# A change to a kernel

A Trainium2 kernel in Tile. Each change is traced through the code before it is run; then its result is given, and at the end why.

## The inputs

From the reference program:

~~~python
D_MODEL = 1024
BATCH = 1
SEQ = 512
DEPTH = 1
GRID_W = 64
CTX_LEN = 256
SSD_HEAD_DIM = 64
SSD_INNER = D_MODEL
SSD_HEADS = SSD_INNER // SSD_HEAD_DIM
SSD_GROUPS = 4
SSD_STATE = 128
SSD_CHUNK = 128
D_CONV = 5
SSD_NORM_EPS = 1e-5
XBC_W = SSD_INNER + 2 * SSD_GROUPS * SSD_STATE
POOL_W = D_MODEL // 2
POOL_WINDOWS = (2, 4, 8, 16)
POOL_GROUPS = len(POOL_WINDOWS)
POOL_GW = POOL_W // POOL_GROUPS
GMLP_W = D_MODEL // 2
GMLP_GROUPS = 4
GMLP_GW = GMLP_W // GMLP_GROUPS
GMLP_CHUNK = 128
LN_EPS = 1e-5
N_BRANCH = 3
MOE_GROUPS = 4
EXPERTS_PER_GROUP = 4
N_EXPERTS = MOE_GROUPS * EXPERTS_PER_GROUP
MOE_TOP_K = 2
D_EXPERT = D_MODEL // 2
RMS_EPS = 1e-6
OFF_Z = 0
OFF_XBC = OFF_Z + SSD_INNER
OFF_DT = OFF_XBC + XBC_W
OFF_POOL = OFF_DT + 2 * SSD_HEADS
OFF_GMLP = OFF_POOL + POOL_W
OFF_GATE = OFF_GMLP + 2 * GMLP_W
PROJ_W = OFF_GATE + N_BRANCH * D_MODEL
kernel_name = 'hybrid_ssd_pool_gmlp_hmoe_dit'
F32 = jnp.float32
~~~

The reference program's inputs, by name, type and shape:

~~~text
x: float32 [1, 512, 1024]
c: float32 [1, 1024]
ctx: float32 [1, 256, 1024]
c_ctx: float32 [1024]
w_mod: float32 [1, 1024, 6144]
b_mod: float32 [1, 6144]
g_norm1: float32 [1, 1024]
g_norm2: float32 [1, 1024]
w_in: float32 [1, 1024, 7712]
conv_w: float32 [1, 5, 2048]
conv_b: float32 [1, 2048]
dt_bias: float32 [1, 2, 16]
a_log: float32 [1, 2, 16]
d_skip: float32 [1, 16]
ssd_norm_g: float32 [1, 1024]
pool_w: float32 [1, 4, 128, 128]
pool_scale: float32 [1, 512]
gmlp_ln_g: float32 [1, 512]
gmlp_ln_b: float32 [1, 512]
gmlp_ws: float32 [1, 4, 128, 128]
gmlp_bs: float32 [1, 4, 128]
w_br_ssd: float32 [1, 1024, 1024]
w_br_pool: float32 [1, 512, 1024]
w_br_gmlp: float32 [1, 512, 1024]
w_o: float32 [1, 1024, 1024]
w_rg: float32 [1, 1024, 4]
b_rg: float32 [1, 4]
w_re: float32 [1, 1024, 16]
b_re: float32 [1, 16]
w_e_in: float32 [1, 16, 1024, 1024]
w_e_out: float32 [1, 16, 512, 1024]
g_final: float32 [1024]
~~~

## The kernel

This version passes the check below. Parts that the changes do not touch are left out, as marked.

~~~python
from contextlib import ExitStack, nullcontext
import concourse.bass as bass
import concourse.tile as tile
from concourse import mybir
from concourse._compat import with_exitstack
FT = mybir.dt.float32
FR = mybir.dt.float32r
BF = mybir.dt.bfloat16
I32 = mybir.dt.int32
AF = mybir.ActivationFunctionType
OP = mybir.AluOpType
PSUM = bass.MemoryType.PSUM
DRAM = bass.MemoryType.DRAM
D = 1024
L = 512
LC = 256
KD = 8
NH = 16
NG = 4
NS = 128
HD = 64
NX = 16
DE = 512
OFF_XBC = 1024
OFF_DT = 3072
OFF_POOL = 3104
OFF_GMLP = 3616
OFF_GATE = 4640
PW = 7712
GW = 64
WINDOWS = (2, 4, 8, 16)
CW = 2 + LC + 2 + L + 2
NOV = 7
def dap(t, off, ap):
    return bass.AP(tensor=t.tensor, offset=t.offset + off, ap=ap)
@with_exitstack
def backbone_kernel(ctx: ExitStack, tc: tile.TileContext, x, c, ctxt, c_ctx, w_mod, b_mod, g_norm1,
# ... lines 38 to 41 left out
    V, S, G, T = nc.vector, nc.scalar, nc.gpsimd, nc.tensor
    def probe(name, t):
        if dbg is not None and name in dbg:
            nc.sync.dma_start(dbg[name], t)
    def pool(name, bufs=1, space=None, side="left"):
        kw = {"space": space} if space else {"reuse_waits": "tile"}
        return tc.tile_pool(name=name, bufs=bufs, **({"side": side} if space is None else {}), **kw)
    cst = ctx.enter_context(pool("cst"))
    drp = ctx.enter_context(pool("drp", space=DRAM))
    eod = drp.tile([2 * L, D], FT)
    rawp = ctx.enter_context(pool("rawp", 4))
    hip = ctx.enter_context(pool("hip", 3))
# ... lines 54 to 56 left out
    tmp = ctx.enter_context(pool("tmp", 3, PSUM))
    small = ctx.enter_context(pool("small", 2))
    def pacc(shape=None):
        return acc.tile(shape or [128, 512], FT, tag="acc", name="pacc")
    def ptmp(shape=None, dt=FT):
        return tmp.tile(shape or [128, 512], dt, tag="tmp", name="ptmp")
    more_hl = []
    nsplit = [0]
    lo_eng = [V]
    def split(raw, n, after=None):
        nsplit[0] += 1
        hp_, lp_ = more_hl if more_hl and nsplit[0] % 4 == 0 else (hip, lop)
        hi = hp_.tile([128, 1024], FR, tag="hi", name="hi")
        lo = lp_.tile([128, 1024], FR, tag="lo", name="lo")
        S.activation(hi[:, :n], raw[:, :n], AF.Copy)
        with tc.issue_after(after.ins) if after else nullcontext():
            lo_eng[0].tensor_tensor(lo[:, :n], raw[:, :n], hi[:, :n].bitcast(FT), op=OP.subtract)
        return hi, lo
    def unit(ap, k, n):
        raw = rawp.tile([128, 1024], FT, tag="raw", name="raw")
        nc.sync.dma_start(raw[:, :k * n].rearrange("p (k n) -> p k n", k=k), ap)
        hi, lo = split(raw, k * n)
        return (hi[:, :k * n].rearrange("p (k n) -> p k n", k=k),
                lo[:, :k * n].rearrange("p (k n) -> p k n", k=k))
    def cols(w, width, k0, k, c0, n):
        return dap(w, k0 * 128 * width + c0, [[width, 128], [128 * width, k], [1, n]])
    def mm3(ps, sh, sl, mh, ml, first, last):
        T.matmul(ps, lhsT=sh, rhs=mh, start=first, stop=False)
        T.matmul(ps, lhsT=sh, rhs=ml, start=False, stop=False)
        T.matmul(ps, lhsT=sl, rhs=mh, start=False, stop=last)
    def rsqrt(outt, ss, n, eps, sl):
        a, y, t = (small.tile([128, 8], FT, tag=f"rs{i}", name=f"rs{i}")[:, sl] for i in range(3))
        V.tensor_scalar(a, ss, 1.0 / n, eps, op0=OP.mult, op1=OP.add)
        S.activation(y, a, AF.Sqrt)
        V.reciprocal(y, y)
        V.tensor_tensor(t, y, y, op=OP.mult)
        V.tensor_tensor(t, t, a, op=OP.mult)
        V.tensor_scalar(t, t, -0.5, 1.5, op0=OP.mult, op1=OP.add)
        V.tensor_tensor(outt, y, t, op=OP.mult)
    def late_rows(stack, rd):
        ap_ = stack.enter_context(pool("lrow"))
        oner = ap_.tile([128, 4], FR)
        V.tensor_copy(oner, ones[:, 0:4])
        def block(b):
            a = ap_.tile([128, D], FT, tag="lacc", name="lacc")
            G.memset(a, 0.0)
            nc.sync.dma_start(a[0:1], dap(b_mod, (2 + b) * D, [[D, 1], [1, D]]))
            for k in range(KD):
                raw = rawp.tile([128, 1024], FT, tag="raw", name="raw")
                nc.sync.dma_start(raw, dap(w_mod, k * 128 * 6144 + (2 + b) * D, [[6144, 128], [1, D]]))
                V.scalar_tensor_tensor(a, raw, sc[:, k:k + 1], a, op0=OP.mult, op1=OP.add)
            hi, lo = split(a, D)
            r = ap_.tile([1, D], FT, name="lr", tag="lr")
            if b == 2:
                gn = ap_.tile([1, D], FT, name="gn2")
                nc.sync.dma_start(gn, dap(g_norm2, 0, [[D, 1], [1, D]]))
            for h in range(2):
                cs = slice(h * 512, (h + 1) * 512)
                pr = ptmp([4, 512])
                T.matmul(pr, lhsT=oner, rhs=hi[:, cs], start=True, stop=False)
                T.matmul(pr, lhsT=oner, rhs=lo[:, cs], start=False, stop=True)
                if b == 2:
                    V.scalar_tensor_tensor(r[:, cs], pr[0:1], 1.0, gn[:, cs], op0=OP.add, op1=OP.mult)
                else:
                    S.activation(r[:, cs], pr[0:1], AF.Copy)
            nc.sync.dma_start(rd[b:b + 1], r)
        return block
    def late_phase(dump):
        mgh, mgl, rowd = dump["mgh"], dump["mgl"], dump["rowd"]
        yp_, hcp = dump["yp_"], dump["hcp"]
        fin = ctx.enter_context(pool("fin"))
        x1 = fin.tile([128, 4, D], FT)
        g2b = fin.tile([128, D], FT)
        more_hl.extend(ctx.enter_context(pool(n)) for n in ("hip2", "lop2"))
        rt = ctx.enter_context(pool("rt"))
        h2d = drp.tile([L, D], FT)
        p6 = ExitStack()
        xp = p6.enter_context(pool("xp2", 2))
        oh = rt.tile([128, 4, 2, 16], FT)
        mb = rt.tile([128, 4, 16], BF)
        rk = rt.tile([128, 4, 16], FT)
        aux = rt.tile([128, 4, 16, 2], FR)
        wsp = rt.tile([128, 4, 16, 2], FR)
        ust = rt.tile([128, 128], BF)
        V.tensor_scalar(ust, jp, 0.0, None, op0=OP.is_gt)
        onb = rt.tile([128, 128], BF)
        V.memset(onb, 1.0)
        thr = rt.tile([128, 4, 4], FT)
# ... lines 145 to 147 left out
        iot = rt.tile([128, 128], FT)
        G.iota(iot, pattern=[[1, 128]], base=-10000, channel_multiplier=0, allow_small_or_imprecise_dtypes=True)
        tb = rt.tile([128, 4, 2], FT)
# ... lines 151 to 154 left out
        off2 = rt.tile([128, 2], FT)
        G.memset(off2[:, 0:1], 1024.0)
        G.memset(off2[:, 1:2], 2048.0)
        V.tensor_copy(aux[:, :, :, 0], tb[:, :, 0:1].to_broadcast([128, 4, 16]))
        g1b = xp.tile([128, D], FT, name="g1b", bufs=1)
        sh2b = xp.tile([128, D], FT, name="sh2b", bufs=1)
        gs2b = xp.tile([128, D], FT, name="gs2b", bufs=1)
        for i, r in enumerate((g1b, sh2b, gs2b, g2b)):
            nc.sync.dma_start(r, dap(rowd, i * D, [[0, 128], [1, D]]))
        mcol = rt.tile([128, 2, KD], FT)
        for i in range(2):
            G.dma_start(mcol[:, i], dap(rowd, (1 + i) * D, [[1, 128], [128, KD]]))
        wrs = rt.tile([128, KD, 20], FT)
# ... lines 168 to 172 left out
        brs = rt.tile([128, 20], FT)
        V.tensor_tensor(brs, pb, brt, op=OP.add)
        s2 = rt.tile([128, 4, 2], FT)
        s3 = rt.tile([128, 4], FT)
        r2 = rt.tile([128, 4], FT)
        lgh = rt.tile([128, 4, 20], FT)
        lg = rt.tile([128, 4, 20], FT)
        h2 = [xp.tile([128, D], FT, name=f"h2{t}", bufs=1) for t in range(4)]
        junk = xp.tile([128, 512], BF, name="junk", bufs=1)
        def evac(t, h, po):
            cs = slice(h * 512, (h + 1) * 512)
            m = h2[t][:, cs]
            V.tensor_tensor(m, po, g1b[:, cs], op=OP.mult)
            V.tensor_tensor(x1[:, t, cs], x1[:, t, cs], m, op=OP.add)
            G.tensor_tensor(m, x1[:, t, cs], gs2b[:, cs], op=OP.mult)
            pt = ptmp([128, 4, 128])
            ht = xp.tile([128, 4, 128], FT, tag="ht", name="ht")
            for k in range(4):
                T.transpose(pt[:, k], x1[:, t, (h * 4 + k) * 128:(h * 4 + k + 1) * 128], ident)
            S.activation(ht, pt, AF.Copy)
            S.activation(junk, x1[:, t, cs], AF.Square, accum_out=s2[:, t, h:h + 1])
            pl = ptmp([128, 20])
            for k in range(4):
                T.matmul(pl, lhsT=ht[:, k], rhs=wrs[:, h * 4 + k], start=k == 0, stop=k == 3)
            if h == 0:
                S.activation(lgh[:, t], pl, AF.Copy)
                return
            V.tensor_tensor(lgh[:, t], lgh[:, t], pl, op=OP.add)
            V.tensor_tensor(s3[:, t:t + 1], s2[:, t, 0:1], s2[:, t, 1:2], op=OP.add)
            r = r2[:, t:t + 1]
            rsqrt(r, s3[:, t:t + 1], D, 1e-6, slice(t, t + 1))
            V.scalar_tensor_tensor(lg[:, t], lgh[:, t], r, brs, op0=OP.mult, op1=OP.add)
            m = h2[t][:, 0:512]
            S.activation(m, m, AF.Copy, scale=r)
            G.tensor_tensor(m, m, sh2b[:, 0:512], op=OP.add)
            m = h2[t][:, 512:D]
            V.scalar_tensor_tensor(m, m, r, sh2b[:, 512:D], op0=OP.mult, op1=OP.add)
            nc.sync.dma_start(h2d[t * 128:(t + 1) * 128], h2[t])
        def wo_unit(u, h):
            return unit(cols(w_o, D, u * 2, 2, h * 512, 512), 2, 512)
        def wo_mm(po, t, u, w):
            ts = slice(t * 128, (t + 1) * 128)
            for kk in range(2):
                k = u * 2 + kk
                mm3(po, mgh[:, k, ts], mgl[:, k, ts], w[0][:, kk], w[1][:, kk], k == 0, k == KD - 1)
        po = [pacc() for _ in range(4)]
        for u in range(4):
            w = wo_unit(u, 0)
            nc.sync.dma_start(x1[:, u], dap(x, u * 128 * D, [[D, 128], [1, D]]))
            for t in range(4):
                wo_mm(po[t], t, u, w)
        ws_ = [wo_unit(u, 1) for u in range(4)]
        for t in range(4):
# ... lines 226 to 236 left out
    def route(lg, oh, mb, rk, aux, wsp, ust, onb, thr, tb):
        AX = mybir.AxisListType.X
        def sm(shape, name):
            return small.tile([128] + shape, FT, tag=name, name=name, bufs=1)
        def b4(v):
            return v.unsqueeze(3).to_broadcast([128, 4, 4, 4])
# ... lines 243 to 247 left out
        V.tensor_reduce(r, c, axis=AX, op=OP.add)
        r5 = r.rearrange("p (t s) j -> p t s j", t=4)
# ... lines 250 to 263 left out
        def weights():
# ... lines 265 to 280 left out
            V.tensor_copy(wsp[:, :, :, 0], vv[:, :, 0])
            V.tensor_tensor(wsp[:, :, :, 1], vv[:, :, 0], wsp[:, :, :, 0].bitcast(FT), op=OP.subtract)
            probe("wt", wt)
        return weights
    def moe(q):
        rt, fin = q["rt"], q["fin"]
        rk, aux, wsp, iot, h2d, off2 = (q[n] for n in ("rk", "aux", "wsp", "iot", "h2d", "off2"))
        x1, g2b = q["x1"], q["g2b"]
        mb, oh, onb = q["mb"], q["oh"], q["onb"]
        raw2 = ctx.enter_context(pool("raw2", 14, side="right"))
        raw3 = ctx.enter_context(pool("raw3", side="right"))
        mp = ctx.enter_context(pool("mp"))
        xg4 = q["yp_"].tile([128, 4, D], FT, tag="y", name="xg4")
        xg = [xg4[:, i] for i in range(2)]
        G.memset(xg4[:, 0:2], 0.0)
        xhl = q["hcp"].tile([128, 4, KD, 128], FR, tag="h", name="xhl")
# ... lines 297 to 299 left out
        ring = [xg4[:, 2], xg4[:, 3]] + [raw3.tile([128, D], FT, name=f"r{i}") for i in range(7)]
        w1rows = w_e_in.rearrange("a e k n -> (a e k) n")
        w2rows = w_e_out.rearrange("a e k n -> (a e k) n")
        nraw = [0]
        chain = [None]
        def munit(e, k, out_w, widx):
            rows = w2rows if out_w else w1rows
            if widx is None:
                n = nraw[0] % 27
                nraw[0] += 1
                if n < 18:
                    p_, tag = (raw2, "raw2") if n < 14 else (rawp, "raw")
                    raw = p_.tile([128, 1024], FT, tag=tag, name=tag)
                else:
                    raw = ring[n - 18]
                r0 = e * (DE if out_w else D) + k * 128
                nc.sync.dma_start(raw, rows[r0:r0 + 128])
            else:
                raw = rawp.tile([128, 1024], FT, tag="raw", name="raw")
                c0 = k + (KD if out_w else 0)
                G.indirect_dma_start(out=raw, out_offset=None, in_=rows,
                                     in_offset=bass.IndirectOffsetOnAxis(ap=widx[:, c0:c0 + 1], axis=0))
            return split(raw, 1024, chain[0] if widx is None and nraw[0] <= 4 else None)
        def x_t(xgt):
            for h in range(2):
                pt = ptmp([128, 4, 128])
                for k in range(4):
                    T.transpose(pt[:, k], xgt[:, (h * 4 + k) * 128:(h * 4 + k + 1) * 128], ident)
                S.activation(xh[:, h * 4:h * 4 + 4], pt, AF.Copy)
                V.tensor_tensor(xl[:, h * 4:h * 4 + 4], pt, xh[:, h * 4:h * 4 + 4].bitcast(FT), op=OP.subtract)
        def e_in(e, widx=None):
            pg = [pacc(), pacc()]
            for k in range(KD):
                wh, wl = munit(e, k, False, widx)
                for h in range(2):
                    cs = slice(h * 512, (h + 1) * 512)
                    mm3(pg[h], xh[:, k], xl[:, k], wh[:, cs], wl[:, cs], k == 0, k == KD - 1)
            hid = mp.tile([128, 512], FT, tag="hid", name="hid")
            S.activation(hid, pg[0], AF.Silu)
            V.tensor_tensor(hid, hid, pg[1], op=OP.mult)
            return hid
        def hid_t(hid):
            pt = ptmp([128, 4, 128])
            for k in range(4):
                T.transpose(pt[:, k], hid[:, k * 128:(k + 1) * 128], ident)
            S.activation(hh, pt, AF.Copy)
            return hh, hl, V.tensor_tensor(hl, pt, hh.bitcast(FT), op=OP.subtract)
        def e_out(e, hhl, widx=None, w=None, halves=None):
            po = [pacc(), pacc()]
            if halves and w is None:
# ... lines 350 to 360 left out
            return po
        def scatter(eo, idx):
            return G.indirect_dma_start(out=eod[:, :], out_offset=bass.IndirectOffsetOnAxis(ap=idx, axis=0),
                                        in_=eo, in_offset=None, bounds_check=2 * L - 1, oob_is_err=False)
        def store(po, wcol, idx):
            eo = mp.tile([128, D], FT, tag="eo", name="eo")
            for h in range(2):
                cs = slice(h * 512, (h + 1) * 512)
                S.activation(eo[:, cs], po[h], AF.Copy, scale=wcol)
                G.tensor_tensor(eo[:, cs], eo[:, cs], g2b[:, cs], op=OP.mult)
            return scatter(eo, idx)
        idx = rt.tile([128, 2, NX], I32, name="idx")
        toki, rowi = idx[:, 0], idx[:, 1]
        wsl = rt.tile([128, NX], FT, name="wsl")
        def slots(e0, e1, w=None):
            px = ptmp([128, 2, 2, 2])
            for e in range(e0, e1):
                if e not in sels:
                    sels[e] = sel2[e % 2]
                    sel_i[e] = V.tensor_tensor(sels[e], iot[:, None, :].to_broadcast([128, 4, 128]),
                                    rk[:, :, e:e + 1].to_broadcast([128, 4, 128]), op=OP.is_equal)
                for n, what in enumerate((aux, wsp)):
                    if w is None or w == n:
                        for t in range(4):
                            T.matmul(px[:, n, e - e0], lhsT=sels[e][:, t], rhs=what[:, t, e], start=t == 0,
                                     stop=t == 3)
            es = slice(e0, e1)
            if w != 1:
                chain[0] = V.tensor_tensor(idx[:, :, es].rearrange("p a e -> p e a"), px[:, 0, :e1 - e0],
                                off2[:, None, :].to_broadcast([128, e1 - e0, 2]), op=OP.add)
            if w != 0:
                V.tensor_reduce(wsl[:, es], px[:, 1, :e1 - e0], axis=mybir.AxisListType.X, op=OP.add)
        sels, sel_i = {}, {}
        def gather(dst, idx):
            G.indirect_dma_start(out=dst, out_offset=None, in_=h2d[:, :],
                                 in_offset=bass.IndirectOffsetOnAxis(ap=idx, axis=0),
                                 bounds_check=L - 1, oob_is_err=False)
        for e in range(2):
            slots(e, e + 1, 0)
            gather(xg[e], toki[:, e:e + 1])
        with tc.issue_after(sel_i[1].ins):
            q["weights"]()
        for t in ring[2:]:
            V.tensor_copy(t[:, 0:1], xg[1][:, 0:1])
        x_t(xg[0])
        own = {}
        def own_rows(e):
            q_ = mp.tile([128, L], FT, tag="eg", name="tokens")
            tokf = rt.tile([128, 1], FT, name=f"tokf{e}")
            G.iota(q_, pattern=[[1, L]], base=0, channel_multiplier=0, allow_small_or_imprecise_dtypes=True)
            V.tensor_copy(tokf, toki[:, e:e + 1])
            sel = raw2.tile([128, L], FR, tag="raw2", name="own")
            V.tensor_scalar(sel, q_, tokf, None, op0=OP.is_equal)
            eh = raw2.tile([128, D], FR, tag="raw2", name="eh")
            el = raw2.tile([128, D], FR, tag="raw2", name="el")
            def half(h, po):
                cs = slice(h * 512, (h + 1) * 512)
                eg = mp.tile([128, 512], FT, tag="eg", name="eg")
                V.scalar_tensor_tensor(eg, po, wsl[:, e:e + 1], g2b[:, cs], op0=OP.mult, op1=OP.mult)
                S.activation(eh[:, cs], eg, AF.Copy)
                V.tensor_tensor(el[:, cs], eg, eh[:, cs].bitcast(FT), op=OP.subtract)
            def add(pt, t, cs, first):
                ts = slice(t * 128, (t + 1) * 128)
                T.matmul(pt, lhsT=sel[:, ts], rhs=eh[:, cs], start=first, stop=False)
                T.matmul(pt, lhsT=sel[:, ts], rhs=el[:, cs], start=False, stop=not first)
# ... lines 426 to 429 left out
        cnt, nov, inc, bas = (rt.tile([128, NX], FT, name=f"ov{i}") for i in range(4))
        V.tensor_copy(cnt, pc_)
        V.tensor_scalar(nov, cnt, 128.0, None, op0=OP.is_gt)
# ... lines 433 to 438 left out
        V.tensor_tensor(bas, inc, nov, op=OP.subtract)
        tot = rt.tile([1, 1], I32, name="tot")
        V.tensor_copy(tot, inc[0:1, 15:16])
        scat = []
        last = NX - 1
        hid = [None] * NX
        def out_step(e):
            sc_ = store(e_out(e, hid[e]), wsl[:, e:e + 1], rowi[:, e:e + 1])
            for o in scat:
                tc.declare_no_dep(sc_.ins, o.ins, reason="rows of other slots")
            scat.append(sc_)
        for e in range(last + 1):
            hid[e] = e_in(e)
            if e == 0:
                slots(0, 2, 1)
                slots(2, 4)
            if 1 < e + 2 < NX:
                gather(xg[e % 2], toki[:, e + 2:e + 3])
            if 2 * e + 4 < NX:
                slots(2 * e + 4, 2 * e + 6)
            if e < last:
                x_t(xg[(e + 1) % 2])
            if 0 < e < last:
                out_step(e - 1)
            hid[e] = hid_t(hid[e])
            if e == last - 1:
                own[e] = own_rows(e)
                e_out(e, hid[e], halves=own[e][1])
        sf = rt.tile([128, 4, 2], FT, name="sf")
        sv = rt.tile([128, 4], FT, name="sv")
        rf = rt.tile([128, 4], FT, name="rf")
        pre = rt.tile([128, 1], FT, name="pre")
        def add_rows(engs, after={}):
            for t in range(4):
                ev = [raw2.tile([128, D], FT, tag="raw2", name="ev") for _ in range(2)]
                for j in range(2):
                    nc.sync.dma_start(ev[j], dap(eod, (t * 256 + j) * D, [[2 * D, 128], [1, D]]))
                for j in range(2):
                    with tc.issue_after(after[engs[t]].ins) if engs[t] in after else nullcontext():
                        engs[t].tensor_tensor(x1[:, t], x1[:, t], ev[j], op=OP.add)
        def finish(t0, t1):
            rsqrt(rf[:, t0:t1], sv[:, t0:t1], D, 1e-6, slice(t0, t1))
            for t in range(t0, t1):
                o = raw2.tile([128, D], FT, tag="raw2", name="o")
                V.scalar_tensor_tensor(o, x1[:, t], rf[:, t:t + 1], gfb, op0=OP.mult, op1=OP.mult)
                nc.sync.dma_start(out[0, t * 128:(t + 1) * 128], o)
# ... lines 485 to 487 left out
        gfb = raw2.tile([128, D], FT, tag="raw2", name="gfb")
        nc.sync.dma_start(gfb, dap(g_final, 0, [[0, 128], [1, D]]))
        e_out(last, hid[last], w=w, halves=own[last][1])
        tc.keep_in_program_order(S.activation(pre, onb[:, 0:1], AF.Sqrt))
        for t in range(4):
            for h in range(2):
# ... lines 494 to 498 left out
                q_ = mp.tile([128, 512], FT, tag="hid", name="sq")
# ... lines 500 to 503 left out
        with tc.If(more > 0):
            zt = raw2.tile([128, D], FT, tag="raw2", name="zt")
# ... lines 506 to 508 left out
            it = rt.tile([128, 1], FT, name="it")
            V.memset(it, 0.0)
            i16 = rt.tile([128, NX], FT, name="i16")
            G.iota(i16, pattern=[[1, NX]], base=0, channel_multiplier=0, allow_small_or_imprecise_dtypes=True)
            wof = rt.tile([128, 12], FT, name="wof")
# ... lines 514 to 517 left out
            with tc.For_i(0, more, 1):
                ox = rt.tile([128, NX], FT, name="ox")
                oy = rt.tile([128, NX], FT, name="oy")
                o1 = rt.tile([128, 4], FT, name="o1")
# ... lines 522 to 527 left out
                rc = rt.tile([128, 4], FT, name="rc")
                au = rt.tile([128, 4, 4], FR, name="au")
                jj = rt.tile([128, 4, 16], FT, name="jj")
# ... lines 531 to 536 left out
                js = rt.tile([128, 4], FT, name="js")
# ... lines 538 to 546 left out
                ow = rt.tile([128, 1], FT, name="ow")
                ti = rt.tile([128, 2], I32, name="oti")
                V.tensor_tensor(ti, px[:, 0:2], off2, op=OP.add)
                V.tensor_reduce(ow, px[:, 2:4], axis=mybir.AxisListType.X, op=OP.add)
                wf = rt.tile([128, 12], FT, name="wf")
                wi = rt.tile([128, 12], I32, name="wi")
# ... lines 553 to 560 left out
            for t in range(4):
                q_ = raw2.tile([128, D], FT, tag="raw2", name="sq")
                S.activation(q_, x1[:, t], AF.Square, accum_out=sv[:, t:t + 1])
            finish(0, 4)
    jp = cst.tile([128, 128], I32)
    G.iota(jp, pattern=[[1, 128]], base=0, channel_multiplier=-1)
    ident = cst.tile([128, 128], FT)
    V.tensor_scalar(ident, jp, 0.0, None, op0=OP.is_equal)
    mge = cst.tile([128, 128], FT)
    V.tensor_scalar(mge, jp, 0.0, None, op0=OP.is_ge)
    mle = cst.tile([128, 128], FT)
    V.tensor_scalar(mle, jp, 0.0, None, op0=OP.is_le)
    ones = cst.tile([128, 128], FT)
    V.memset(ones, 1.0)
    prow = rawp.tile([128, 1024], FT, tag="raw", name="prow")[:, :128]
# ... lines 576 to 584 left out
    crow = rawp.tile([128, 1024], FT, tag="raw", name="crow")[:80, :128]
# ... lines 586 to 589 left out
    pcol = cst.tile([128, 208], FT)
    V.tensor_copy(pcol[:, :76], pp0[:, :76])
    V.tensor_copy(pcol[:, 128:208], pp0[:, 128:208])
    sc = cst.tile([128, 16], FT)
    S.activation(sc, pcol[:, 0:16], AF.Silu)
    bsc1 = cst.tile([128, 8], FT)
    V.tensor_scalar(bsc1, pcol[:, 32:40], 1.0, None, op0=OP.add)
    dtb = cst.tile([128, 32], FT)
    G.dma_start(dtb, dap(dt_bias, 0, [[0, 128], [1, 32]]))
    aneg = cst.tile([128, 32], FT)
    G.dma_start(aneg, dap(a_log, 0, [[0, 128], [1, 32]]))
    dsk = cst.tile([128, 16], FT)
    G.dma_start(dsk, dap(d_skip, 0, [[0, 128], [1, 16]]))
    brt = cst.tile([128, 20], FT)
    G.dma_start(brt[:, 0:4], dap(b_rg, 0, [[0, 128], [1, 4]]))
    G.dma_start(brt[:, 4:20], dap(b_re, 0, [[0, 128], [1, 16]]))
    wrt = cst.tile([128, KD, 20], FT)
# ... lines 607 to 609 left out
    hcp = ctx.enter_context(pool("hcp"))
    hC = hcp.tile([128, 2, KD, LC], FR, tag="h", name="hC")
    hCh, hCl = hC[:, 0], hC[:, 1]
    htp = ph.enter_context(pool("htp"))
    hTh = htp.tile([128, KD, L], FR)
    hTl = htp.tile([128, KD, L], FR)
    gs = cst.tile([128, KD, 2], FT)
    sh = cst.tile([128, KD, 2], FT)
    cs4 = cst.tile([128, KD, 4], FR)
# ... lines 619 to 621 left out
    sel4 = cst.tile([4, 2], FT)
    V.tensor_tensor(sel4, ident[0:4, 0:2], ident[0:4, 2:4], op=OP.add)
    with ExitStack() as p1:
        xp = p1.enter_context(pool("xp"))
        f1p = p1.enter_context(pool("f1p", 2))
        xt = {}
        ss = cst.tile([128, 6], FT)
        rstd = cst.tile([128, 6], FT)
        def load_x(t):
            xi = xp.tile([128, D], FT, name=f"x{t}")
            src, off = (ctxt, t) if t < 2 else (x, t - 2)
            nc.sync.dma_start(xi, dap(src, off * 128 * D, [[D, 128], [1, D]]))
            xt[t] = xi
            sq = f1p.tile([128, D], FT, tag="sq", name="sq", bufs=1)
            S.activation(sq, xi, AF.Square, accum_out=ss[:, t:t + 1])
        def norm_x(t0, t1):
            rsqrt(rstd[:, t0:t1], ss[:, t0:t1], D, 1e-6, slice(t0, t1))
            for t in range(t0, t1):
                V.tensor_scalar(xt[t], xt[t], rstd[:, t:t + 1], None, op0=OP.mult)
        for hf in range(2):
            pm = [ptmp([4, 512]) for _ in range(2)]
            for k in range(KD):
                raw = rawp.tile([128, 1024], FT, tag="raw", name="raw")
# ... lines 645 to 659 left out
            mrow = f1p.tile([4, 2, 512], FT, tag="mrow", name="mrow")
# ... lines 661 to 667 left out
            def bc(c0):
                return pcol[:, c0 + hf * 4:c0 + hf * 4 + 4].unsqueeze(2).to_broadcast([128, 4, 2])
# ... lines 670 to 672 left out
            for j in range(hf * 4, hf * 4 + 4):
                for dst_h, dst_l, ts, q in ((hTh, hTl, range(2, 6), 0), (hCh, hCl, range(2), 1)):
# ... lines 675 to 678 left out
                    f = f1p.tile([128, 512], FT, tag="f", name="f")
# ... lines 680 to 682 left out
                    V.tensor_tensor(dst_l[:, j, :], f[:, :n], dst_h[:, j, :].bitcast(FT), op=OP.subtract)
    yp_ = ctx.enter_context(pool("yp", side="right"))
    ytok = yp_.tile([128, 4, D], FT, tag="y", name="ytok")
    sq_ = ExitStack()
    ssd = sq_.enter_context(pool("ssd", side="right"))
    dtt = ssd.tile([128, 6, 32], FT)
    ag = ssd.tile([128, 6, 32], FT)
    cdec = ssd.tile([128, 6, 32], FT)
    dtde = ssd.tile([128, 6, 32], FT)
    nag = ssd.tile([128, 6, 32], FT)
    expa = ssd.tile([128, 6, 32], FT)
    agd = drp.tile([4, 4, 2, 4, 128], FT)
    zero = ssd.tile([128, 128], FT)
# ... lines 696 to 698 left out
    def dt_phase():
        with ExitStack() as p:
# ... lines 701 to 707 left out
            dr = dp.tile([32, 768], FT, name="dr")
# ... lines 709 to 713 left out
            w = [dp.tile([128, 6, 32], FT, name=f"dw{i}") for i in range(6)]
# ... lines 715 to 729 left out
            ea = dp.tile([128, 32], FT, name="ea")
# ... lines 731 to 748 left out
            ar = dp.tile([32, 4, 128], FT, name="ar")
# ... lines 750 to 755 left out
    xr = [cvp.tile([128, CW], FT, name=f"xr{i}") for i in range(2)]
# ... lines 757 to 759 left out
    cvw = sq_.enter_context(pool("cvw", 2, side="right"))
    xrn = [0]
    def conv_tile(ct, px, pcx):
# ... lines 763 to 770 left out
        o = cvw.tile([128, CW - 4], FT, tag="cv", name="cv")
        oo = o[:, lo0:]
        def wcol(j):
            return pcol[:, 128 + j * 16 + ct:129 + j * 16 + ct]
# ... lines 775 to 777 left out
        if isC:
            CT[ct - 12] = xtp.tile([128, L], FT, tag="CT", name="CT")
            S.activation(CT[ct - 12], oo, AF.Silu)
            return
        if ct >= 8:
            BT[ct - 8] = xtp.tile([128, L], FT, tag="BT", name="BT")
            btok[ct - 8] = xtp.tile([128, 6, 128], FT, tag="btok", name="btok")
# ... lines 785 to 788 left out
        else:
            S.activation(o, o, AF.Silu)
            xs = o[:, LC + 2:]
            if ct % 2 == 0:
                xtok[ct // 2] = xtp.tile([128, 6, 256], FT, tag="xtok", name="xtok")
# ... lines 794 to 802 left out
    def xbc_tile(ct):
        px = pacc()
        pcx = None
        wh, wl = unit(cols(w_in, PW, 0, KD, OFF_XBC + ct * 128, 128), KD, 128)
        for k in range(KD):
            mm3(px, wh[:, k], wl[:, k], hTh[:, k, :], hTl[:, k, :], k == 0, k == KD - 1)
        if ct < 12:
            if pc2[1] % 2 == 0:
                pc2[0] = cxp.tile([128, 2, LC], FT, tag="cx", name="pc2")
            pcx = pc2[0][:, pc2[1] % 2]
            pc2[1] += 1
            for k in range(KD):
                mm3(pcx, wh[:, k], wl[:, k], hCh[:, k, :], hCl[:, k, :], k == 0, k == KD - 1)
        conv_tile(ct, px, pcx)
# ... lines 817 to 819 left out
    wsT = mixp.tile([128, 4, 128], FT)
    mixb = mixp.tile([128, 4, 128], FT)
    pwt = mixp.tile([128, 4, 128], FT)
    inv = mixp.tile([128, 4, 72], FT)
    def mix_prep():
        mx = rawp.tile([128, 1024], FT, tag="raw", name="mx")
# ... lines 826 to 834 left out
        T.matmul(pr, lhsT=ones, rhs=wsT, start=True, stop=True)
# ... lines 836 to 852 left out
    ep = sq_.enter_context(pool("ep", 2, side="right"))
    epw = sq_.enter_context(pool("epw", 4, side="right"))
    def ssd_group(g):
        xt_ = xtok[g]
        x4 = xt_.rearrange("p t (k d) -> p t k d", k=4)
        def hb(t, a, b, d, n=64):
            return t[:, a:b, d * 16 + g * 4:d * 16 + g * 4 + 4].unsqueeze(3).to_broadcast([128, b - a, 4, n])
        xe = [hp.tile([128, 5, 4, 64], FT, tag=f"xe{d}", name=f"xe{d}") for d in range(2)]
# ... lines 861 to 863 left out
        xd = hp.tile([128, 4, 4, 64], FT, tag="xd", name="xd")
        for k in range(4):
            S.activation(xd[:, :, k], x4[:, 2:6, k], AF.Copy, scale=dsk[:, g * 4 + k:g * 4 + k + 1])
        hin = [hp.tile([128, 4, 4, 64], FT, tag=f"h{d}", name=f"h{d}") for d in range(2)]
        hc = [hp.tile([128, 4, 64], FT, tag=f"hc{d}", name=f"hc{d}") for d in range(2)]
# ... lines 869 to 884 left out
        for cc in range(4):
# ... lines 886 to 889 left out
            w = wts[g, cc]
            cs = CT[g][:, cc * 128:(cc + 1) * 128]
            for d in range(2):
                T.matmul(pfb[:, d], lhsT=cs, rhs=hin[d][:, cc], start=True, stop=True)
            for k in range(4):
                T.matmul(pd[:, k], lhsT=w[:, k, :], rhs=x4[:, 2 + cc, k], start=True, stop=True)
            yv = ytok[:, cc, g * 256:(g + 1) * 256].rearrange("p (k d) -> p k d", k=4)
            t1 = ep.tile([128, 2, 4, 64], FT, tag="y1", name="y1")
            ea = expa[:, 2 + cc].rearrange("p (d h) -> p d h", d=2)[:, :, g * 4:g * 4 + 4]
            V.tensor_tensor(t1, pfb, ea.unsqueeze(3).to_broadcast([128, 2, 4, 64]), op=OP.mult)
            V.tensor_tensor(t1[:, 0], t1[:, 0], t1[:, 1], op=OP.add)
# ... lines 901 to 904 left out
    def ssd_decay(g):
        for cc in range(4):
            t = 2 + cc
            agb = ep.tile([128, 2, 4, 128], FT, tag="agb", name="agb")
# ... lines 909 to 913 left out
            cbl = ep.tile([128, 128], FT, tag="cbl", name="cbl")
            cbu = ep.tile([128, 128], FT, tag="cbu", name="cbu")
            V.tensor_tensor(cbl, pcb, mge, op=OP.mult)
            V.tensor_tensor(cbu, pcb, mle, op=OP.mult)
            w = epw.tile([128, 4, 128], FT, tag="w", name="w")
# ... lines 919 to 931 left out
    def tm_block(w, width, c0):
        pv = [pacc() for _ in range(4)]
        for u in range(4):
            wh, wl = unit(cols(w, width, u * 2, 2, c0, 512), 2, 512)
            for kk in range(2):
                k = u * 2 + kk
                for t in range(4):
                    a, b = hTh[:, k, t * 128:(t + 1) * 128], hTl[:, k, t * 128:(t + 1) * 128]
                    T.matmul(pv[t], lhsT=a, rhs=wh[:, kk], start=k == 0, stop=False)
                    T.matmul(pv[t], lhsT=a, rhs=wl[:, kk], start=False, stop=False)
                    T.matmul(pv[t], lhsT=b, rhs=wh[:, kk], start=False, stop=k == KD - 1)
        return pv
    def cm_block(w, width, c0, sh_, sl_, kn=KD):
        px = [pacc(), pacc()]
        for u in range(kn // 4):
            wh, wl = unit(cols(w, width, u * 4, 4, c0, 256), 4, 256)
            for i in range(2):
                for kk in range(4):
                    k = u * 4 + kk
                    mm3(px[i], wh[:, kk, i * 128:(i + 1) * 128], wl[:, kk, i * 128:(i + 1) * 128],
                        sh_[:, k, :], sl_[:, k, :], k == 0, k == kn - 1)
        return px
    def split_to(dh, dl, f):
        S.activation(dh, f, AF.Copy)
        V.tensor_tensor(dl, f, dh.bitcast(FT), op=OP.subtract)
    def z_block(b):
        pz = tm_block(w_in, PW, b * 512)
        for t in range(4):
            S.activation(ytok[:, t, b * 512:(b + 1) * 512], pz[t], AF.Silu)
    def bc(g):
        xbc_tile(8 + g)
        xbc_tile(12 + g)
    def xx(g):
        xbc_tile(2 * g)
        xbc_tile(2 * g + 1)
# ... lines 967 to 982 left out
    ygh = brp.tile([128, 4, L], FR)
    ygl = brp.tile([128, 4, L], FR)
    yph = brp.tile([128, 4, L], FR)
    ypl = brp.tile([128, 4, L], FR)
    with ExitStack() as p3:
        gp = p3.enter_context(pool("gp"))
        hx = hcp.tile([128, 4096], FT, tag="h", name="hx")
# ... lines 990 to 992 left out
        def v_block():
            pv = tm_block(w_in, PW, OFF_GMLP + 512)
            for t in range(4):
                v = vt[:, t]
                S.activation(v, pv[t], AF.Gelu_apprx_tanh)
                bn = small.tile([128, 6], FT, tag="bn", name="bn")
                mv = small.tile([128, 2], FT, tag="mv", name="mv")
                rv = small.tile([128, 1], FT, tag="rv", name="rv")
                V.bn_stats(bn, v)
                V.bn_aggr(mv, bn)
                rsqrt(rv, mv[:, 1:2], 1.0, 1e-5, slice(0, 1))
                V.tensor_scalar(v, v, mv[:, 0:1], rv, op0=OP.subtract, op1=OP.mult)
        def u_block(b):
            pu = cm_block(w_in, PW, OFF_GMLP + b * 256, hTh, hTl)
            for i in range(2):
                g = b * 2 + i
                u = gp.tile([128, 512], FT, tag="u", name="u", bufs=2)
# ... lines 1010 to 1020 left out
        def pool_block(b, engs):
            pp = cm_block(w_in, PW, OFF_POOL + b * 256, hTh, hTl)
            for i in (1, 0):
                gi = b * 2 + i
                E = engs[i]
# ... lines 1026 to 1033 left out
                bufs = [gp.tile([128, 8, 80], FT, tag=f"b{j}", name=f"b{j}") for j in range(2)]
# ... lines 1035 to 1040 left out
                rp = gp.tile([128, 24, 64], FT, tag="rp", name="rp")
# ... lines 1042 to 1047 left out
                rb = [gp.tile([128, 24, 64], FT, tag="r0", name="r0"), rp]
# ... lines 1049 to 1054 left out
                o = gp.tile([128, 512], FT, tag=f"o", name=f"o", bufs=2)
# ... lines 1056 to 1060 left out
        def pool_out(b):
            for gi in (b * 2, b * 2 + 1):
                py = ptmp()
                T.matmul(py, lhsT=pwt[:, gi], rhs=po_[gi], start=True, stop=True)
                S.activation(yph[:, gi], py, AF.Copy, scale=pcol[:, 64 + gi:65 + gi])
                V.scalar_tensor_tensor(ypl[:, gi], py, pcol[:, 64 + gi:65 + gi], yph[:, gi].bitcast(FT),
                                       op0=OP.mult, op1=OP.subtract)
# ... lines 1068 to 1075 left out
    ysh = brp.tile([128, KD, L], FR)
    ysl = brp.tile([128, KD, L], FR)
    with ExitStack() as p4:
        zp = p4.enter_context(pool("zp"))
        sy = cst.tile([128, 4], FT)
        ry = cst.tile([128, 4], FT)
        for t in range(4):
            q = zp.tile([128, D], FT, tag="sqy", name="sqy")
            S.activation(q, ytok[:, t], AF.Square, accum_out=sy[:, t:t + 1])
        rsqrt(ry, sy, D, 1e-5, slice(0, 4))
        for t in range(4):
            V.tensor_scalar(ytok[:, t], ytok[:, t], ry[:, t:t + 1], None, op0=OP.mult)
        for k in range(KD):
            py = ptmp()
            for t in range(4):
                T.transpose(py[:, t * 128:(t + 1) * 128], ytok[:, t, k * 128:(k + 1) * 128], ident)
            gc = pcol[:, 56 + k:57 + k]
            S.activation(ysh[:, k], py, AF.Copy, scale=gc)
            V.scalar_tensor_tensor(ysl[:, k], py, gc, ysh[:, k].bitcast(FT), op0=OP.mult, op1=OP.subtract)
    mgl = hcp.tile([128, KD, L], FR, tag="h", name="mgl")
    mgh = yp_.tile([128, KD, L], FR, tag="y", name="mgh")
    rowd = drp.tile([4, D], FT)
    with ExitStack() as p5:
        lrow = late_rows(p5, rowd)
        sgp = p5.enter_context(pool("sgp", 2))
        for b in range(4):
            m = [sgp.tile([128, 512], FT, tag=f"mg{i}", name=f"mg{i}", bufs=1) for i in range(2)]
            for j, (gi, wb, kn, bh, bl) in enumerate(((1, w_br_pool, 4, yph, ypl), (2, w_br_gmlp, 4, ygh, ygl),
# ... lines 1104 to 1106 left out
                for i in range(2):
                    q = sgp.tile([128, 512], FT, tag=f"sg{i}", name=f"sg{i}")
# ... lines 1109 to 1111 left out
                for i in range(2):
                    if j == 0:
                        V.tensor_tensor(m[i], sg[i], pb[i], op=OP.mult)
                    else:
                        V.tensor_tensor(sg[i], sg[i], pb[i], op=OP.mult)
                        V.tensor_tensor(m[i], m[i], sg[i], op=OP.add)
                    if j == 2:
                        split_to(mgh[:, b * 2 + i], mgl[:, b * 2 + i], m[i])
# ... lines 1120 to 1124 left out
_INS = ['x', 'c', 'ctx', 'c_ctx', 'w_mod', 'b_mod', 'g_norm1', 'g_norm2', 'w_in', 'conv_w', 'conv_b',
# ... lines 1126 to 1128 left out
def kernel(**inputs):
# ... lines 1130 to 1134 left out
    for name in _INS:
        a = _np.ascontiguousarray(inputs[name])
        arrays[f"in_{name}_dram"] = a
        args.append(nc.dram_tensor(f"in_{name}_dram", a.shape, mybir.dt.from_np(a.dtype),
                                   kind="ExternalInput").ap())
    args.append(nc.dram_tensor("out_0_dram", (1, L, D), FT, kind="ExternalOutput").ap())
# ... lines 1141 to 1145 left out
~~~

## The check

Each version is built for the chip and then run in the instruction-level simulator with its race detector on. The run must end, and the outputs must be finite and agree with the reference within bounds. A version can fail by a data race, a semaphore race, a deadlock, NaN or inf, wrong values, a read of memory that it has not written, or a refusal by the build. The simulator fills memory that was never written with NaN and refuses most reads of bytes that still belong to an earlier tile. Tile gives a tile its slot at its first write; tiles of one tag take their slots in the order in which the code first writes them, while other ready work may be reordered; a deadlock over slots is found when the kernel is built.

## Change 1, to the kernel above

~~~diff
--- before.py
+++ after.py
@@ -130,13 +130,14 @@
         more_hl.extend(ctx.enter_context(pool(n)) for n in ("hip2", "lop2"))
         rt = ctx.enter_context(pool("rt"))
         h2d = drp.tile([L, D], FT)
+        raw3 = ctx.enter_context(pool("raw3"))
         p6 = ExitStack()
         xp = p6.enter_context(pool("xp2", 2))
         oh = rt.tile([128, 4, 2, 16], FT)
         mb = rt.tile([128, 4, 16], BF)
         rk = rt.tile([128, 4, 16], FT)
-        aux = rt.tile([128, 4, 16, 2], FR)
-        wsp = rt.tile([128, 4, 16, 2], FR)
+        aw = rt.tile([128, 4, 16, 4], FR)
+        aux, wsp = aw[:, :, :, 0:2], aw[:, :, :, 2:4]
         ust = rt.tile([128, 128], BF)
         V.tensor_scalar(ust, jp, 0.0, None, op0=OP.is_gt)
         onb = rt.tile([128, 128], BF)
@@ -156,9 +157,9 @@
         G.memset(off2[:, 0:1], 1024.0)
         G.memset(off2[:, 1:2], 2048.0)
         V.tensor_copy(aux[:, :, :, 0], tb[:, :, 0:1].to_broadcast([128, 4, 16]))
-        g1b = xp.tile([128, D], FT, name="g1b", bufs=1)
-        sh2b = xp.tile([128, D], FT, name="sh2b", bufs=1)
-        gs2b = xp.tile([128, D], FT, name="gs2b", bufs=1)
+        g1b = raw3.tile([128, D], FT, tag="r4", name="g1b")
+        sh2b = raw3.tile([128, D], FT, tag="r5", name="sh2b")
+        gs2b = raw3.tile([128, D], FT, tag="r6", name="gs2b")
         for i, r in enumerate((g1b, sh2b, gs2b, g2b)):
             nc.sync.dma_start(r, dap(rowd, i * D, [[0, 128], [1, D]]))
         mcol = rt.tile([128, 2, KD], FT)
@@ -177,7 +178,7 @@
         r2 = rt.tile([128, 4], FT)
         lgh = rt.tile([128, 4, 20], FT)
         lg = rt.tile([128, 4, 20], FT)
-        h2 = [xp.tile([128, D], FT, name=f"h2{t}", bufs=1) for t in range(4)]
+        h2 = [raw3.tile([128, D], FT, tag=f"r{t}", name=f"h2{t}") for t in range(4)]
         junk = xp.tile([128, 512], BF, name="junk", bufs=1)
         def evac(t, h, po):
             cs = slice(h * 512, (h + 1) * 512)
@@ -214,7 +215,7 @@
             ts = slice(t * 128, (t + 1) * 128)
             for kk in range(2):
                 k = u * 2 + kk
-                mm3(po, mgh[:, k, ts], mgl[:, k, ts], w[0][:, kk], w[1][:, kk], k == 0, k == KD - 1)
+                mm3(po, mgh[t // 2][:, k, t % 2 * 128:t % 2 * 128 + 128], mgl[:, k, ts], w[0][:, kk], w[1][:, kk], k == 0, k == KD - 1)
         po = [pacc() for _ in range(4)]
         for u in range(4):
             w = wo_unit(u, 0)
@@ -284,20 +285,24 @@
         return weights
     def moe(q):
         rt, fin = q["rt"], q["fin"]
-        rk, aux, wsp, iot, h2d, off2 = (q[n] for n in ("rk", "aux", "wsp", "iot", "h2d", "off2"))
+        rk, aw, aux, wsp, iot, h2d, off2 = (q[n] for n in ("rk", "aw", "aux", "wsp", "iot", "h2d", "off2"))
         x1, g2b = q["x1"], q["g2b"]
         mb, oh, onb = q["mb"], q["oh"], q["onb"]
         raw2 = ctx.enter_context(pool("raw2", 14, side="right"))
-        raw3 = ctx.enter_context(pool("raw3", side="right"))
+        raw3, (hip2, lop2) = q["raw3"], more_hl
+        more_hl.clear()
         mp = ctx.enter_context(pool("mp"))
-        xg4 = q["yp_"].tile([128, 4, D], FT, tag="y", name="xg4")
-        xg = [xg4[:, i] for i in range(2)]
-        G.memset(xg4[:, 0:2], 0.0)
+        xg2 = q["yp_"].tile([128, 2, D], FT, tag="y1", name="xg2")
+        xg = [xg2[:, i] for i in range(2)]
+        G.memset(xg2, 0.0)
         xhl = q["hcp"].tile([128, 4, KD, 128], FR, tag="h", name="xhl")
         xh, xl = xhl[:, 0], xhl[:, 1]
         hh, hl = xhl[:, 2, 0:4], xhl[:, 2, 4:8]
         sel2 = [xhl[:, 3, 0:4], xhl[:, 3, 4:8]]
-        ring = [xg4[:, 2], xg4[:, 3]] + [raw3.tile([128, D], FT, name=f"r{i}") for i in range(7)]
+        rr = [raw3.tile([128, D], FT, tag=f"r{i}", name=f"r{i}") for i in range(7)]
+        ry_ = q["yp_"].tile([128, 2, D], FT, tag="y0", name="ry")
+        ring = [rr[0], rr[1], ry_[:, 0], ry_[:, 1], hip2.tile([128, D], FT, tag="hi", name="rh"),
+                lop2.tile([128, D], FT, tag="lo", name="rl"), rr[4], rr[2], rr[5], rr[6], rr[3]]
         w1rows = w_e_in.rearrange("a e k n -> (a e k) n")
         w2rows = w_e_out.rearrange("a e k n -> (a e k) n")
         nraw = [0]
@@ -305,7 +310,7 @@
         def munit(e, k, out_w, widx):
             rows = w2rows if out_w else w1rows
             if widx is None:
-                n = nraw[0] % 27
+                n = nraw[0] % 29
                 nraw[0] += 1
                 if n < 18:
                     p_, tag = (raw2, "raw2") if n < 14 else (rawp, "raw")
@@ -327,13 +332,15 @@
                     T.transpose(pt[:, k], xgt[:, (h * 4 + k) * 128:(h * 4 + k + 1) * 128], ident)
                 S.activation(xh[:, h * 4:h * 4 + 4], pt, AF.Copy)
                 V.tensor_tensor(xl[:, h * 4:h * 4 + 4], pt, xh[:, h * 4:h * 4 + 4].bitcast(FT), op=OP.subtract)
-        def e_in(e, widx=None):
+        def e_in(e, widx=None, amid=None):
             pg = [pacc(), pacc()]
             for k in range(KD):
                 wh, wl = munit(e, k, False, widx)
                 for h in range(2):
                     cs = slice(h * 512, (h + 1) * 512)
                     mm3(pg[h], xh[:, k], xl[:, k], wh[:, cs], wl[:, cs], k == 0, k == KD - 1)
+                if amid and k == (6 if e == 0 else 3):
+                    amid(e)
             hid = mp.tile([128, 512], FT, tag="hid", name="hid")
             S.activation(hid, pg[0], AF.Silu)
             V.tensor_tensor(hid, hid, pg[1], op=OP.mult)
@@ -373,23 +380,21 @@
         toki, rowi = idx[:, 0], idx[:, 1]
         wsl = rt.tile([128, NX], FT, name="wsl")
         def slots(e0, e1, w=None):
-            px = ptmp([128, 2, 2, 2])
+            px = ptmp([128, 2, 4])
+            cs = slice(0, 4) if w is None else slice(w * 2, w * 2 + 2)
             for e in range(e0, e1):
                 if e not in sels:
                     sels[e] = sel2[e % 2]
                     sel_i[e] = V.tensor_tensor(sels[e], iot[:, None, :].to_broadcast([128, 4, 128]),
                                     rk[:, :, e:e + 1].to_broadcast([128, 4, 128]), op=OP.is_equal)
-                for n, what in enumerate((aux, wsp)):
-                    if w is None or w == n:
-                        for t in range(4):
-                            T.matmul(px[:, n, e - e0], lhsT=sels[e][:, t], rhs=what[:, t, e], start=t == 0,
-                                     stop=t == 3)
+                for t in range(4):
+                    T.matmul(px[:, e - e0, cs], lhsT=sels[e][:, t], rhs=aw[:, t, e, cs], start=t == 0, stop=t == 3)
             es = slice(e0, e1)
             if w != 1:
-                chain[0] = V.tensor_tensor(idx[:, :, es].rearrange("p a e -> p e a"), px[:, 0, :e1 - e0],
+                chain[0] = V.tensor_tensor(idx[:, :, es].rearrange("p a e -> p e a"), px[:, :e1 - e0, 0:2],
                                 off2[:, None, :].to_broadcast([128, e1 - e0, 2]), op=OP.add)
             if w != 0:
-                V.tensor_reduce(wsl[:, es], px[:, 1, :e1 - e0], axis=mybir.AxisListType.X, op=OP.add)
+                V.tensor_reduce(wsl[:, es], px[:, :e1 - e0, 2:4], axis=mybir.AxisListType.X, op=OP.add)
         sels, sel_i = {}, {}
         def gather(dst, idx):
             G.indirect_dma_start(out=dst, out_offset=None, in_=h2d[:, :],
@@ -400,7 +405,7 @@
             gather(xg[e], toki[:, e:e + 1])
         with tc.issue_after(sel_i[1].ins):
             q["weights"]()
-        for t in ring[2:]:
+        for t in ring[8:]:
             V.tensor_copy(t[:, 0:1], xg[1][:, 0:1])
         x_t(xg[0])
         own = {}
@@ -447,15 +452,16 @@
             for o in scat:
                 tc.declare_no_dep(sc_.ins, o.ins, reason="rows of other slots")
             scat.append(sc_)
-        for e in range(last + 1):
-            hid[e] = e_in(e)
+        def between(e):
             if e == 0:
                 slots(0, 2, 1)
                 slots(2, 4)
-            if 1 < e + 2 < NX:
+            elif 2 * e + 2 < NX:
+                slots(2 * e + 2, 2 * e + 4)
+            if e + 2 < NX:
                 gather(xg[e % 2], toki[:, e + 2:e + 3])
-            if 2 * e + 4 < NX:
-                slots(2 * e + 4, 2 * e + 6)
+        for e in range(last + 1):
+            hid[e] = e_in(e, amid=between)
             if e < last:
                 x_t(xg[(e + 1) % 2])
             if 0 < e < last:
@@ -682,7 +688,8 @@
                     S.activation(dst_h[:, j, :], f[:, :n], AF.Copy)
                     V.tensor_tensor(dst_l[:, j, :], f[:, :n], dst_h[:, j, :].bitcast(FT), op=OP.subtract)
     yp_ = ctx.enter_context(pool("yp", side="right"))
-    ytok = yp_.tile([128, 4, D], FT, tag="y", name="ytok")
+    ytok2 = [yp_.tile([128, 2, D], FT, tag=f"y{i}", name="ytok") for i in range(2)]
+    ytok = [ytok2[t // 2][:, t % 2] for t in range(4)]
     sq_ = ExitStack()
     ssd = sq_.enter_context(pool("ssd", side="right"))
     dtt = ssd.tile([128, 6, 32], FT)
@@ -893,7 +900,7 @@
                 T.matmul(pfb[:, d], lhsT=cs, rhs=hin[d][:, cc], start=True, stop=True)
             for k in range(4):
                 T.matmul(pd[:, k], lhsT=w[:, k, :], rhs=x4[:, 2 + cc, k], start=True, stop=True)
-            yv = ytok[:, cc, g * 256:(g + 1) * 256].rearrange("p (k d) -> p k d", k=4)
+            yv = ytok[cc][:, g * 256:(g + 1) * 256].rearrange("p (k d) -> p k d", k=4)
             t1 = ep.tile([128, 2, 4, 64], FT, tag="y1", name="y1")
             ea = expa[:, 2 + cc].rearrange("p (d h) -> p d h", d=2)[:, :, g * 4:g * 4 + 4]
             V.tensor_tensor(t1, pfb, ea.unsqueeze(3).to_broadcast([128, 2, 4, 64]), op=OP.mult)
@@ -957,7 +964,7 @@
     def z_block(b):
         pz = tm_block(w_in, PW, b * 512)
         for t in range(4):
-            S.activation(ytok[:, t, b * 512:(b + 1) * 512], pz[t], AF.Silu)
+            S.activation(ytok[t][:, b * 512:(b + 1) * 512], pz[t], AF.Silu)
     def bc(g):
         xbc_tile(8 + g)
         xbc_tile(12 + g)
@@ -1081,19 +1088,19 @@
         ry = cst.tile([128, 4], FT)
         for t in range(4):
             q = zp.tile([128, D], FT, tag="sqy", name="sqy")
-            S.activation(q, ytok[:, t], AF.Square, accum_out=sy[:, t:t + 1])
+            S.activation(q, ytok[t], AF.Square, accum_out=sy[:, t:t + 1])
         rsqrt(ry, sy, D, 1e-5, slice(0, 4))
         for t in range(4):
-            V.tensor_scalar(ytok[:, t], ytok[:, t], ry[:, t:t + 1], None, op0=OP.mult)
+            V.tensor_scalar(ytok[t], ytok[t], ry[:, t:t + 1], None, op0=OP.mult)
         for k in range(KD):
             py = ptmp()
             for t in range(4):
-                T.transpose(py[:, t * 128:(t + 1) * 128], ytok[:, t, k * 128:(k + 1) * 128], ident)
+                T.transpose(py[:, t * 128:(t + 1) * 128], ytok[t][:, k * 128:(k + 1) * 128], ident)
             gc = pcol[:, 56 + k:57 + k]
             S.activation(ysh[:, k], py, AF.Copy, scale=gc)
             V.scalar_tensor_tensor(ysl[:, k], py, gc, ysh[:, k].bitcast(FT), op0=OP.mult, op1=OP.subtract)
     mgl = hcp.tile([128, KD, L], FR, tag="h", name="mgl")
-    mgh = yp_.tile([128, KD, L], FR, tag="y", name="mgh")
+    mgh = [yp_.tile([128, KD, 256], FR, tag=f"y{i}", name="mgh") for i in range(2)]
     rowd = drp.tile([4, D], FT)
     with ExitStack() as p5:
         lrow = late_rows(p5, rowd)
@@ -1116,7 +1123,9 @@
                         V.tensor_tensor(sg[i], sg[i], pb[i], op=OP.mult)
                         V.tensor_tensor(m[i], m[i], sg[i], op=OP.add)
                     if j == 2:
-                        split_to(mgh[:, b * 2 + i], mgl[:, b * 2 + i], m[i])
+                        for n in range(2):
+                            ns = slice(n * 256, n * 256 + 256)
+                            split_to(mgh[n][:, b * 2 + i], mgl[:, b * 2 + i, ns], m[i][:, ns])
             lrow(b)
     bp.close()
     ph.close()
~~~

### Trace

1. Hunks in order.
- a. New pool `raw3` (bufs 1) opened in `late_phase` before `p6`; `aux`, `wsp` become views of one tile `aw` [128,4,16,4] FR.
- b. `g1b`, `sh2b`, `gs2b` move to `raw3` tags r4, r5, r6.
- c. `h2[t]` move to `raw3` tags r0..r3.
- d. `wo_mm` indexes `mgh[t // 2]` at columns `t % 2 * 128`.
- e. `moe`: takes `q["aw"]`, `q["raw3"]`; `hip2`, `lop2` taken from `more_hl`, then cleared; `xg2` on tag y1; ring of 11.
- f. `nraw[0] % 29`.
- g. `e_in` gains `amid`, called at k = 6 (e = 0) or k = 3.
- h. `slots`: `px` [128,2,4], one accumulation group per expert.
- i. The dummy copy runs over `ring[8:]`.
- j. `between(e)` holds the slots and gather calls.
- k. `ytok` split into tags y0, y1; `mgh` split likewise; `split_to` per 256 columns.

2. Names. The lines that fill `q` (226 to 236) are left out, as are further uses of `aux` and `wsp`; whether `q` carries "aw" and "raw3" cannot be traced and the verdict does not rest on it. The name `dump` for the earlier hand-over and the diff's lack of a dict hunk are consistent with the locals being passed.

3. Ring count. 14 `raw2` + 4 `rawp` + 11 ring entries = 29, so `ring[n - 18]` runs 0..10, in bounds. The list has rr[0], rr[1], ry_[:,0], ry_[:,1], rh, rl, rr[4], rr[2], rr[5], rr[6], rr[3]: 11 entries. The count agrees.

4. Slot succession on the single-buffer tags. Can a ring tile wait for a slot whose holder waits on it?
- rr[0..3] follow `h2[0..3]`, last read by `nc.sync.dma_start(h2d[...], h2[t])`.
- rr[4..6] follow `g1b`, `sh2b`, `gs2b`, last read in `evac`.
- `ry_` (y0) follows `mgh[0]`, `xg2` (y1) follows `mgh[1]`, last read by `wo_mm`.
- rh, rl follow the last `hi`/`lo` in `hip2`/`lop2`, read by the `wo_mm` matmuls.
All these readers belong to the late phase and depend on nothing in `moe`. `more_hl.clear()` sends every later `split` to `(hip, lop)`, so no new `hi` tile asks for the slot that rh keeps. No cycle forms.

5. The four `w_o` units held at once in `ws_` still use `more_hl`, since the clear happens only in `moe`; three `hip` slots plus one `hip2` slot cover them as `nsplit[0] % 4` hits once in four calls.

6. Ring tiles are written whole by `nc.sync.dma_start(raw, rows[r0:r0 + 128])` before `split` reads them. The dummy copy writes column 0 of rr[5], rr[6], rr[3] from `xg[1]`, which `G.memset(xg2, 0.0)` and the gather have written. FT to FT on VectorE in SBUF is legal.

7. Shapes on y0, y1. `ytok2` [128,2,1024] fp32 = 8 KiB; `mgh[i]` [128,8,256] = 8 KiB; `xg2`, `ry_` 8 KiB. Total 16 KiB, as the old tag "y". For t = 0..3 `wo_mm` reads mgh[0] 0:128, mgh[0] 128:256, mgh[1] 0:128, mgh[1] 128:256, matching tokens 0..511 written by `split_to(mgh[n][:, b * 2 + i], ..., m[i][:, ns])`. Space: 28 KiB leaves `xp2` for `raw3`, and the old 28 KiB right-side `raw3` is gone; no growth.

8. `slots` in PSUM. Expert e0 writes `px[:, 0, cs]` with start at t = 0 and stop at t = 3, then e0 + 1 writes `px[:, 1, cs]`. The Trainium skill, PSUM — Partial Sum Buffer, states that a `first_mm` matmul clears the bits of the bank but not the data, and that matmuls complete in program order. The first group is finished before the second starts, so its sums stay. The reads match the writes: w = 0 reads 0:2, w = 1 reads 2:4, None both.

9. The new place of `slots`: inside the open groups on `pg[0]`, `pg[1]`. Does its start flag clear their bits? `px` comes from pool `tmp`, `pg` from `acc`; PSUM tiles are padded to a bank and both are live, so the banks differ. The groups on `pg` continue adding.

10. With `w is None` the matmul reads `aw[:, t, e, 0:4]`, needing `wsp`. The first such call is `slots(2, 4)` in `between(0)`, after `q["weights"]()` wrote `wsp[:, :, :, 0]` and `[..., 1]`. The earlier calls `slots(e, e + 1, 0)` read only 0:2; column 0 is written by `V.tensor_copy(aux[:, :, :, 0], ...)`, and the writer of column 1 lies in left-out lines. The moving operand is 2 or 4 contiguous FR elements at offsets of 8 or 16 bytes, aligned to the element size.

11. Index written before use, by trip.
- e = 0: `slots(0, 2, 1)` with sels[0], sels[1] intact in `sel2`, then `slots(2, 4)` rewrites `sel2`; gather reads toki[2]. Written.
- e = 1: slots(4, 6); gather toki[3], written at e = 0.
- e = 2: slots(6, 8); gather toki[4], written at e = 1.
- e = 6: 14 < 16, slots(14, 16); gather toki[8], written at e = 3.
- e = 7: 16 < 16 false; all experts 0..15 are covered.
- e = 13: gather toki[15]; e = 14, 15: none.
`out_step(e - 1)` needs wsl[e - 1], rowi[e - 1], long written.

12. Does the gather into `xg[e % 2]` come before that buffer is consumed? For e = 0 `x_t(xg[0])` precedes the loop. For e = 5, `xg[1]` held expert 5 and was transposed by `x_t(xg[(4 + 1) % 2])` in trip 4. After `e_in(5)`, `x_t(xg[0])` reads expert 6, gathered in `between(4)`. The `e_in` matmuls read `xh`, `xl`, not `xg`. The write-after-read is on one tile and Tile tracks it.

13. `chain[0]` is read by `munit` only while `nraw[0] <= 4`, that is k = 0..3 of e = 0; `amid` fires at k = 6, so it is still the instruction from `slots(1, 2, 0)`. No edge points backward. Three `tmp` slots suffice: `px` is released by the two VectorE reads that follow it.

14. `sel2` shares tile `xhl` with `xh`, `xl`, now written during `e_in`. The bytes are disjoint (`xhl[:, 3]` against `xhl[:, 0:2]`); a coarse dependency would follow trace order and only serialize.

15. Weighing. No fault is shown by the printed lines. The riskiest new access is the long-lived ring tile rh in `hip2` under tag "hi", closed by `more_hl.clear()`; next is the start flag of `slots` inside the open `pg` groups, closed by `px = ptmp([128, 2, 4])` lying in another pool. The remaining doubt lies in left-out lines (the `q` keys, pool closing order). The version is expected to pass.

Verdict before the run: it passes the check (chance of passing: 77 in 100).

### Result

The version passed the check.

## Why change 1 passed

A near version deadlocked:

~~~text
DeadlockException: Deadlock detected!
Tile hx_2942 (needed by I-3005, InstMemset from kernel.py::1035) is waiting for a slot of tag 'h' of pool 'hcp' (bufs=1); all of that tag's slots are held by hC_129.
Tile ytok_528 (needed by I-1201, InstActivation from kernel.py::966) is waiting for a slot of tag 'y0' of pool 'yp' (bufs=1); all of that tag's slots are held by ytok_527.
Tile ytok_530 (needed by I-1203, InstActivation from kernel.py::966) is waiting for a slot of tag 'y1' of pool 'yp' (bufs=1); all of that tag's slots are held by ytok_529.
[cut]
~~~

From that version to this one:

~~~diff
--- before.py
+++ after.py
@@ -689,5 +689,6 @@
                     V.tensor_tensor(dst_l[:, j, :], f[:, :n], dst_h[:, j, :].bitcast(FT), op=OP.subtract)
     yp_ = ctx.enter_context(pool("yp", side="right"))
-    ytok = [yp_.tile([128, 2, D], FT, tag=f"y{i}", name="ytok")[:, j] for i in range(2) for j in range(2)]
+    ytok2 = [yp_.tile([128, 2, D], FT, tag=f"y{i}", name="ytok") for i in range(2)]
+    ytok = [ytok2[t // 2][:, t % 2] for t in range(4)]
     sq_ = ExitStack()
     ssd = sq_.enter_context(pool("ssd", side="right"))
~~~

The easiest place to break was the split of tag "y" into y0 and y1 in pool `yp`, which has one slot per tag. The rule comes from the code and the message: a tag with bufs=1 holds one live tile, and the next tile of that tag gets the slot only after every reader of the holder is done.

`ytok2 = [yp_.tile([128, 2, D], FT, tag=f"y{i}", name="ytok") for i in range(2)]` makes one tile per tag, and `ytok2[t // 2][:, t % 2]` gives four views of those two tiles. The later tiles on these tags (`mgh[0]` then `ry_`, `mgh[1]` then `xg2`) follow only after the holder's last read.

The near version called `yp_.tile` inside both loops: four tiles, two per tag. The message shows ytok_528 waiting for 'y0' held by ytok_527, and ytok_530 for 'y1' held by ytok_529, each needed by the activation at line 966, the Silu in `z_block` (line 967 of the passing version, which has one line more above it). The holders are last read by the transposes after `rsqrt(ry, sy, D, 1e-5, slice(0, 4))`, and that call needs the squares of all four token blocks, so the slots never free. The wait of hx_2942 on hC_129 is likely a consequence. A deadlock found at build gives no program; the passing version was not run on a chip.

The trace in hindsight. The forecast held. Steps 4 and 7 decided it: succession on the single-slot tags, and `ytok2` as 8 KiB per tag. Neither asked how many tiles are live per tag during the `ytok` stage, the point at which the near version deadlocked.

One count in step 13 is loose: `px` has two VectorE reads only when `w` is None, and one in `slots(e, e + 1, 0)` and `slots(0, 2, 1)`.

Step 2 rested on left-out lines (the `q` keys, other uses of `aux` and `wsp`), step 10 on the unseen writer of `aux` column 1, step 5 on the unseen later use of `ws_`, and step 7's "no growth" on totals without the pool lifetimes. The pass settles these for the build and the simulator: keys present, bytes written, space sufficient, pool order accepted.

To carry over. When a tile is split over new tags with bufs=1, count the `tile()` calls per tag, comprehensions included, and check that no two tiles of one tag must be live together; parts that share a slot at the same time have to be views of one tile.
